# A change to a kernel

A Trainium2 kernel in Tile for eight cores. Each change is traced through the code before it is run; then its result is given, and at the end why.

## The inputs

From the reference program:

~~~python
D_MODEL = 1024
BATCH = 1
SEQ = 256
DEPTH = 2
CTX_LEN = 256
GRID_W = 64
POOL_GROUPS = 4
POOL_WINDOWS = (2, 4, 8, 16)
POOL_GROUP_DIM = 64
POOL_WIDTH = POOL_GROUPS * POOL_GROUP_DIM
NA_HEADS = 4
NA_HEAD_DIM = 64
NA_WIDTH = NA_HEADS * NA_HEAD_DIM
NA_WIN_ROWS = 8
NA_WIN_COLS = 16
NA_QCOLS = 16
NA_KCOLS = NA_QCOLS + NA_WIN_COLS
SGU_GROUPS = 4
SGU_GROUP_DIM = 64
SGU_WIDTH = SGU_GROUPS * SGU_GROUP_DIM
SGU_CHUNK = 128
MLA_HEADS = 4
MLA_Q_RANK = 256
MLA_KV_RANK = 128
MLA_NOPE_DIM = 64
MLA_ROPE_DIM = 32
MLA_V_DIM = 64
MLA_WIDTH = MLA_HEADS * MLA_V_DIM
MLA_SCALE = (MLA_NOPE_DIM + MLA_ROPE_DIM) ** -0.5
ROPE_BASE = 10000.0
ATTN_Q_BLOCK = 128
MIX_WIDTH = POOL_WIDTH + NA_WIDTH + SGU_WIDTH + MLA_WIDTH
IN_A = POOL_WIDTH
IN_B = 3 * NA_WIDTH
IN_C = 2 * SGU_WIDTH
IN_D = MLA_Q_RANK + MLA_KV_RANK + MLA_ROPE_DIM
OFF_B = IN_A
OFF_C = OFF_B + IN_B
OFF_D = OFF_C + IN_C
IN_WIDTH = OFF_D + IN_D
N_EXPERTS = 16
N_EXPERT_GROUPS = 4
TOP_K = 2
D_EXPERT = 256
~~~

The reference program's inputs, by name, type and shape, before any split over the cores:

~~~text
x: bfloat16 [1, 256, 1024]
c: bfloat16 [1, 1024]
ctx: bfloat16 [1, 256, 1024]
c_ctx: bfloat16 [1024]
ada_w: bfloat16 [2, 1024, 6144]
ada_b: bfloat16 [2, 6144]
norm1_g: bfloat16 [2, 1024]
norm2_g: bfloat16 [2, 1024]
w_in: bfloat16 [2, 1024, 1952]
w_out: bfloat16 [2, 1024, 1024]
pool_w: bfloat16 [2, 4, 64, 64]
pool_s: bfloat16 [2, 256]
na_rpb: bfloat16 [2, 4, 15, 31]
sgu_norm_g: bfloat16 [2, 256]
sgu_w: bfloat16 [2, 4, 128, 128]
sgu_b: bfloat16 [2, 4, 128]
mla_q_norm_g: bfloat16 [2, 256]
mla_w_uq: bfloat16 [2, 256, 384]
mla_kv_norm_g: bfloat16 [2, 128]
mla_w_ukv: bfloat16 [2, 128, 512]
router_w: bfloat16 [1024, 16]
router_b: bfloat16 [16]
moe_w_gate: bfloat16 [2, 16, 1024, 256]
moe_w_up: bfloat16 [2, 16, 1024, 256]
moe_w_down: bfloat16 [2, 16, 256, 1024]
final_g: bfloat16 [1024]
~~~

## The kernel

This version passes the check below. Parts that the changes do not touch are left out, as marked.

~~~python
import numpy as np
import ml_dtypes
import concourse.bass as bass
from concourse import mybir
BF = mybir.dt.bfloat16
HF = mybir.dt.float16
F32 = mybir.dt.float32
ACTF = mybir.ActivationFunctionType
ALU = mybir.AluOpType
AX = mybir.AxisListType
G8 = [list(range(8))]
EPS = 1e-6
# ... lines 13 to 66 left out
def kernel(tc, ins, outs):
# ... lines 68 to 79 left out
    V, S, P, T, Y = nc.vector, nc.scalar, nc.gpsimd, nc.tensor, nc.sync
    def act(out, in_, func, **kw):
        return nc.scalar.activation(out=out, in_=in_, func=func, **kw)
    import contextlib
    with contextlib.ExitStack() as es:
# ... lines 85 to 88 left out
        def t_(shape, dt, name, tag=None):
            return sb.tile(shape, dt, name=name, tag=tag) if tag else sb.tile(shape, dt, name=name)
        def w_(shape, dt, name):
            return wk.tile(shape, dt, name=name, tag=name)
# ... lines 93 to 95 left out
        def big(name):
            return pb.tile([128, 512], F32, name=name, tag="big")
        def small(name):
            return pz.tile([128, 512], F32, name=name, tag="small")
# ... lines 100 to 103 left out
        cst = t_([128, 512], BF, "cst")
        xrow = t_([64, 1024], BF, "xrow", tag="xrow")
        ada = [t_([128, 6144], BF, "ada0", tag="ada")]
# ... lines 107 to 112 left out
        idb, flip, mask = cst[:, 0:128], cst[:, 128:256], cst[:, 256:512]
# ... lines 114 to 126 left out
        def load_win_a(l, mid=None):
# ... lines 128 to 137 left out
        def load_win_b(l, mid=None):
# ... lines 139 to 159 left out
        ones = t_([128, 128], BF, "ones")
# ... lines 161 to 170 left out
        V.tensor_copy(out=cT[:], in_=psc[:])
        ce = t_([128, 2], F32, "ce")
        V.tensor_scalar(out=ce[:], in0=cT[:], scalar1=-80.0, scalar2=None, op0=ALU.max)
        act(ce[:], ce[:], ACTF.Exp, scale=-1.0)
        V.tensor_scalar(out=ce[:], in0=ce[:], scalar1=1.0, scalar2=None, op0=ALU.add)
        V.reciprocal(out=ce[:], in_=ce[:])
        sc = t_([128, 2], HF, "sc")
        V.tensor_tensor(out=sc[:], in0=cT[:], in1=ce[:], op=ALU.mult)
        vec = t_([128, 136], F32, "vec")
# ... lines 180 to 182 left out
        class Modulation:
            def __init__(self, l, c0, c1):
                self.l, self.c0, self.c1, self.n = l, c0, c1, c1 - c0
            def partial(self):
                l, c0, n = self.l, self.c0, self.n
                ps = small("psm")
                for o in range(n):
                    T.matmul(ps[:, 2 * o : 2 * o + 2], ada[l][:, 128 * (c0 + o) : 128 * (c0 + o) + 128], sc[:], start=True, stop=True)
                mine = w_([128, 96], F32, "mine")
                V.tensor_copy(out=mine[:, 0 : 2 * n], in_=ps[:, 0 : 2 * n])
                self.every = every = t_([128, 8, 96], F32, f"ev{l}{c0}", tag="ev")[:, :, 0 : 2 * n]
                with tc.collective(replica_groups=G8, shared_outs=[every], sems=1) as cc:
                    (recv,) = cc.sems
                    inc = cc.remote_dma_broadcast_einops(every, mine[:, 0 : 2 * n], remote_sem=recv, repeat="R p f -> S p R f")
                    cc.wait_inc(recv, inc, acquire=[every])
                    sent.append(cc.last_trigger)
            def finish(self):
                l, c0, c1, n = self.l, self.c0, self.c1, self.n
                red = w_([128, 96], F32, "red")
                V.tensor_reduce(out=red[:, 0 : 2 * n], in_=self.every.rearrange("p r c -> p c r"), axis=AX.X, op=ALU.add)
                V.tensor_tensor(
                    out=MOD[l][:, c0:c1, :],
                    in0=red[:, 0 : 2 * n].rearrange("p (m v) -> p m v", v=2),
                    in1=vec[:, 48 * l + c0 : 48 * l + c1].unsqueeze(2).to_broadcast([128, n, 2]),
                    op=ALU.add,
                )
                for which, A, gcol in ((1, A1, 96), (4, A2, 112)):
                    if c0 <= 8 * which < c1:
                        V.scalar_tensor_tensor(out=A[l][:], in0=MOD[l][:, 8 * which : 8 * which + 8, :], scalar=1.0,
                                               in1=vec[:, gcol + 8 * l : gcol + 8 * l + 8].unsqueeze(2).to_broadcast([128, 8, 2]), op0=ALU.add, op1=ALU.mult)
        def modv(l, which, v):
            return MOD[l][:, 8 * which : 8 * which + 8, v]
        mod_a = Modulation(0, 0, 16)
        def bc(ap, n=32):
            return ap.unsqueeze(2).to_broadcast([128, ap.shape[1], n])
        def inv_rms_a(x):
            sq = w_([128, 8, 32], BF, "sq")
            ms = small("ms")
            for hf in range(2):
                act(sq[:, 4 * hf : 4 * hf + 4], x[:, 4 * hf : 4 * hf + 4], ACTF.Square)
                for k in range(4 * hf, 4 * hf + 4):
                    T.matmul(ms[:, 0:32], ones[:], sq[:, k, :], start=(k == 0), stop=(k == 7))
            return ms
        def inv_rms_b(ms):
            lr = w_([128, 32], F32, "lr")
            act(lr[:], ms[:, 0:32], ACTF.Ln, scale=1.0 / 1024, bias=eps[:])
            act(lr[:], lr[:], ACTF.Exp, scale=-0.5)
            return lr[:].unsqueeze(1).to_broadcast([128, 8, 32])
# ... lines 231 to 238 stand in the diff
            def apply(self, out_h, out_f=None):
                t1 = self.t1
                V.tensor_tensor(out=t1[:], in0=t1[:], in1=self.lrb, op=ALU.mult)
                ready = V.tensor_tensor(out=out_h[:], in0=t1[:], in1=bc(self.b), op=ALU.add)
                if out_f is not None:
                    V.tensor_tensor(out=out_f[:], in0=t1[:], in1=bc(self.b), op=ALU.add)
# ... lines 245 to 260 left out
        xT = [t_([128, 8, 32], F32, f"xT{v}") for v in range(2)]
        XN, psx = [], []
        def plain(v):
            psx.append(pz.tile([128, 8, 32], BF, name=f"psx{v}", tag="small"))
            for k in range(8):
                T.transpose(psx[v][:, k, :], xrow[32 * v : 32 * v + 32, 128 * k : 128 * k + 128], idb[32 * v : 32 * v + 32, 32 * v : 32 * v + 32])
            lrb = inv_rms_b(inv_rms_a(psx[v]))
            act(xT[v][:], psx[v][:], ACTF.Copy)
            xb = w_([128, 8, 32], HF, "hb")
            ready.append(V.tensor_tensor(out=xb[:], in0=psx[v][:], in1=lrb, op=ALU.mult))
# ... lines 271 to 273 left out
        mod_a.partial()
        plain(1)
        psv = pz.tile([128, 96 + 40], BF, name="psv", tag="small")
        T.transpose(psv[:, 0:96], vr1[:], idb[0:96, 0:96])
        T.transpose(psv[:, 96:136], vr2[:], idb[0:40, 0:40])
        V.tensor_copy(out=vec[:], in_=psv[:])
# ... lines 280 to 286 stand in the diff
        Y.dma_start(out=u0[:], in_=ins["mla_w_uq"].rearrange("l (j p) c -> p (l j) c", p=128))
        ukv = t_([128, 2, 128], BF, "ukv")
        Y.dma_start(out=ukv[:], in_=ins["mla_w_ukv"].rearrange("l p c -> p l c"))
        rope = t_([128, 384], F32, "rope")
        Y.dma_start(out=rope[64:128], in_=rkq_d[bass.ds(s, 1)].rearrange("a p f -> (a p) f"))
        ropek, ropeq = rope[:, 0:256], rope[:, 256:384]
        BA = []
        def load_bias(l):
            ba = t_([128, 2, 4, 64], BF, f"biasa{l}")
            rp = ins["na_rpb"]
            for qr in range(4):
                base = l * 465 + (7 - qr) * 31 + 15 - 63
                src = bass.AP(rp.tensor if hasattr(rp, "tensor") else rp, base, [[1, 64], [31, 4], [1, 64]])
# ... lines 300 to 306 left out
        def load_ada(l, c0, c1):
            for c in range(c0, c1, 1024):
                paced(Y.dma_start(out=ada[l][:, c : c + 1024], in_=ins["ada_w"][l, :, c : c + 1024]))
        wo, wg, wu, wd = [], [], [], []
# ... lines 311 to 321 left out
        def load_up(l, e, gate=None):
            for t, nm in ((wg[l], "moe_w_gate"), (wu[l], "moe_w_up")):
                for kk in range(0, 8, 4):
                    q = Y.dma_start(out=t[:, e, kk : kk + 4], in_=ins[nm][l, e].rearrange("(k p) f -> p k f", p=128)[:, kk : kk + 4])
                    if gate is not None:
                        after(q, gate)
                        gate = None
# ... lines 329 to 333 left out
        def mid0():
            Y.dma_start(out=cst[:, 128:512], in_=cst_d[:, 128:512])
# ... lines 336 to 343 left out
        Y.dma_start(out=band[:], in_=band_d[bass.ds(pid, 1)].rearrange("a (k p) f -> p (a k) f", p=128))
# ... lines 345 to 347 left out
        Y.dma_start(out=sgub[64:128], in_=ins["sgu_b"].rearrange("l g q -> g l q").to_broadcast([64, 2, 128]))
        load_ada(0, 2048, 6144)
        rw0 = t_([128, 8, 16], BF, "rw0")
        rb0 = t_([64, 16], BF, "rb0")
        load_wo(0)
        Y.dma_start(out=rw0[:], in_=ins["router_w"].rearrange("(k p) e -> p k e", p=128))
        Y.dma_start(out=rb0[:], in_=ins["router_b"][:].unsqueeze(0).to_broadcast([64, 16]))
# ... lines 355 to 363 stand in the diff
            for b in range(4):
                P.tensor_copy(out=uq[:, :, 96 + 8 * b : 104 + 8 * b], in_=u0[:, :, 64 + 8 * (b ^ 1) : 72 + 8 * (b ^ 1)])
        sm = t_([128, 4], F32, "sm")
        wsT = t_([128, 2, 128], BF, "wsT")
        rw = t_([128, 8, 16], F32, "rw")
        rb = t_([64, 16], F32, "rb")
        def small_tables():
            pss_ = pz.tile([128, 4], BF, name="pssm", tag="small")
            T.transpose(pss_[64:128], smb[:], idb[0:4, 0:4])
            V.tensor_copy(out=sm[64:128], in_=pss_[64:128])
            pst = pz.tile([128, 256], BF, name="pst", tag="small")
            for l in range(2):
                T.transpose(pst[:, 128 * l : 128 * l + 128], ws0[:, l], idb)
            V.tensor_copy(out=wsT[:].rearrange("p l q -> p (l q)"), in_=pst[:])
        def make_bias(l):
            bo = t_([128, 256], BF, f"biaso{l}")
            pfl = pb.tile([128, 2, 4, 64], F32, name=f"pfl{l}", tag="big")
            T.matmul(pfl[:].rearrange("p a b c -> p (a b c)"), flip, BA[l][:].rearrange("p a b c -> p (a b c)"), start=True, stop=True)
            for hf in range(2):
                V.tensor_tensor(
                    out=bo[:].rearrange("p (b r z t) -> p z b r t", b=2, r=4, z=2)[:, hf],
                    in0=pfl[:, bass.ds(s, 1), 2 * hf : 2 * hf + 2].rearrange("p a b (r t) -> p (a b) r t", t=16),
                    in1=mask.rearrange("p (b r z t) -> p z b r t", b=2, r=4, z=2)[:, hf], op=ALU.add)
            return bo
        KEY = {}
        def keyset(l):
            KEY[l] = dict(
                kna=w_([64, 512], HF, "kna"), kml=w_([96, 512], HF, "kml"),
                vml=w_([128, 4, 64], HF, "vml"), tok=w_([128, 4, 128], HF, "tok"))
        QRY = {}
        class InProj:
            def __init__(self, l, v, hl):
                self.l, self.v, self.hl = l, v, hl
                self.c = slice(256 * v, 256 * v + 256)
# ... lines 398 to 406 stand in the diff
                for k in range(8):
                    T.matmul(pa[:, 0:256], W4[l][:, k, 256:384], self.nat(k), start=(k == 0), stop=(k == 7))
                self.sqk = w_([128, 256], BF, "sqk")
                act(self.sqk[:], pa[:, 0:256], ACTF.Square)
                self.ckg = w_([128, 256], HF, "ckg")
                if v == 0:
                    act(self.ckg[:], pa[:, 0:256], ACTF.Copy, scale=gqk[:, 4 + l : 5 + l])
                else:
                    V.tensor_scalar(out=self.ckg[:], in0=pa[:, 0:256], scalar1=gqk[:, 4 + l : 5 + l], scalar2=None, op0=ALU.mult)
            def cq(self):
                l = self.l
                hown = self.hown
                self.pc = pc = big("pc")
                for j in range(2):
                    for k in range(8):
                        T.matmul(pc[:, 128 * j : 128 * j + 128], W4[l][:, k, 128 * j : 128 * j + 128], hown[:, k, :], start=(k == 0), stop=(k == 7))
                self.sqq = w_([128, 256], BF, "sqq")
                act(self.sqq[:], pc[:, 0:256], ACTF.Square)
                self.cqg = w_([128, 2, 128], HF, "cqg")
                for j in range(2):
                    V.tensor_scalar(out=self.cqg[:, j], in0=pc[:, 128 * j : 128 * j + 128], scalar1=gqk[:, 2 * l + j : 2 * l + j + 1], scalar2=None, op0=ALU.mult)
            def keys_na(self):
                l, v, K, c = self.l, self.v, self.K, self.c
                pa_ = big("pb_")
                for k in range(8):
                    T.matmul(pa_[:, 256:512], W1[l][:, k, :], self.nat(k), start=(k == 0), stop=(k == 7))
                act(K["kna"][:, c], pa_[0:64, 256:512], ACTF.Copy)
                if v == 0:
                    r1, r2 = (w_([128, 256], F32, "se") for i in range(2))
                    V.tensor_tensor(out=r1[64:96], in0=pa_[64:96, 256:512], in1=ropek[64:96], op=ALU.mult)
# ... lines 437 to 455 left out
            def q_na(self):
                l, hown = self.l, self.hown
                self.pc = pc = big("pd_")
                for k in range(8):
                    T.matmul(pc[:, 256:384], W3[l][:, k, :], hown[:, k, :], start=(k == 0), stop=(k == 7))
                self.qna = w_([64, 128], HF, "qna")
                act(self.qna[:], pc[0:64, 256:384], ACTF.Copy, scale=0.125)
            def q_ml(self):
                l, v, sqq, cqg = self.l, self.v, self.sqq, self.cqg
                pq = small("pq")
                for j in range(2):
                    T.matmul(pq[:, 0:128], ones[:], sqq[:, 128 * j : 128 * j + 128], start=(j == 0), stop=(j == 1))
# ... lines 468 to 470 left out
                act(rq[:], pq[:, 0:128], ACTF.Ln, scale=1.0 / 256, bias=eps[:])
                act(rq[:], rq[:], ACTF.Exp, scale=-0.5, bias=lnm[:])
                self.qml = qml = w_([96, 128], HF, "qml")
                if v == 0:
                    V.tensor_tensor(out=qml[0:64], in0=pq[0:64, 128:256], in1=rq[0:64], op=ALU.mult)
                    rtq = w_([128, 128], F32, "rtq")
                    V.tensor_tensor(out=rtq[64:128], in0=rq[64:128], in1=ropeq[64:128], op=ALU.mult)
                    r3, r4 = w_([128, 128], F32, "r3"), w_([128, 128], F32, "r4")
                    V.tensor_tensor(out=r3[64:96], in0=pq[64:96, 128:256], in1=rtq[64:96], op=ALU.mult)
                    V.tensor_tensor(out=r4[64:96], in0=pq[96:128, 128:256], in1=rtq[96:128], op=ALU.mult)
                    P.tensor_tensor(out=qml[64:96], in0=r3[64:96], in1=r4[64:96], op=ALU.add)
                else:
                    V.tensor_tensor(out=qml[:], in0=pq[0:96, 128:256], in1=rq[0:96], op=ALU.mult)
            def sgu(self):
                l, pc, hown = self.l, self.pc, self.hown
                for k in range(8):
                    T.matmul(pc[:, 384:448], hown[:, k, :], WT[l][:, k, 128:192], start=(k == 0), stop=(k == 7))
                xs = t_([128, 192], F32, f"gx{l}{self.v}", tag=f"gx")
                V.tensor_scalar(out=xs[:], in0=pc[:, 256:448], scalar1=-7.5, scalar2=None, op0=ALU.max)
                self.xs = xs
            def gelu(self, step):
# ... lines 492 to 506 stand in the diff
                    act(sv[:], self.ge[:, 128:192], ACTF.Square, accum_out=ssv[:])
                    act(ssv[:], ssv[:], ACTF.Ln, scale=1.0 / 64, bias=eps[:])
                    act(ssv[:], ssv[:], ACTF.Exp, scale=-0.5)
                if step == 4:
                    self.vg = w_([128, 64], HF, "vg")
                    V.tensor_scalar(out=self.vg[:], in0=self.ge[:, 128:192], scalar1=self.ssv[:], scalar2=None, op0=ALU.mult)
            def tok(self, pool):
                l, v, K = self.l, self.v, self.K
                pk = small("pk")
                n = 128 if pool else 64
                for j in range(2):
                    for k in range(8):
                        T.matmul(pk[:, 128 * j : 128 * j + n], self.nat(k)[:, 128 * j : 128 * j + 128], WT[l][:, k, 0:n], start=(k == 0), stop=(k == 7))
                act(K["tok"][:, 2 * v : 2 * v + 2, 0:n], pk[:, 0:256].rearrange("p (j c) -> p j c", j=2)[:, :, 0:n], ACTF.Copy)
        def st(ap):
            return ap.rearrange("p (r t) -> p r t", t=16)
        class Attend:
            def __init__(self, v, q, kT, vt, bias):
                self.v, self.q, self.kT, self.vt, self.bias = v, q, kT, vt, bias
                self.n, self.c0 = (512, 0) if v == 0 else (256, 256)
            def scores(self, ps):
                self.ps = ps
                q, kT, n, c0 = self.q, self.kT, self.n, self.c0
                if self.bias is not None:
                    T.matmul(ps[:, 0:256], idb, self.bias[:], start=True, stop=False)
                    T.matmul(ps[:, 0:256], q, kT[:, 0:256], start=False, stop=True)
# ... lines 533 to 538 stand in the diff
                act(pr[:, 0:n], ps, ACTF.Exp, bias=nm[:], accum_out=rs[:])
                self.rs = rs
            def diag(self):
                rs = self.rs
                V.reciprocal(out=rs[:], in_=rs[:])
                self.dg = w4_([128, 128], HF, "dg")
                V.tensor_scalar(out=self.dg[:], in0=idb, scalar1=rs[:], scalar2=None, op0=ALU.mult)
            def turn(self):
                n = self.n
                pt = big("psT")
                for j in range(n // 128):
                    T.matmul(pt[:, 128 * j : 128 * j + 128], self.pr[:, 128 * j : 128 * j + 128], self.dg[:], start=True, stop=True)
                self.pts = pts = w_([128, 512], HF, "pts")
                half = n // 2
                act(pts[:, 0:half], pt[:, 0:half], ACTF.Copy)
                V.tensor_copy(out=pts[:, half:n], in_=pt[:, half:n])
            def values(self, dst):
                po = small("po")
                nt = self.n // 128
                for j in range(nt):
                    T.matmul(po[0:64, 0:128], self.vt[:, (self.c0 // 128) + j, 0:64], self.pts[:, 128 * j : 128 * j + 128], start=(j == 0), stop=(j == nt - 1))
                V.tensor_copy(out=dst, in_=st(po[0:64, 0:128]))
        BIAS = {}
        class Mix:
            def __init__(self, l, v, I):
# ... lines 564 to 566 left out
                self.na = Attend(v, I.qna[:], K["kna"], K["tok"], BIAS[l] if v == 0 else None)
                self.mla = Attend(v, I.qml[:], K["kml"], K["vml"], None)
            def dst(self, pair, off):
                return self.ml[off : off + 64, :, pair, :]
            def pool(self):
                l, v, K = self.l, self.v, KEY[self.l]
                self.pd = pd = small("pd")
                for hf in range(2):
                    T.matmul(pd[0:64, 0:128], K["tok"][:, 2 * v + hf, 64:128], band[:, hf, :], start=(hf == 0), stop=(hf == 1))
                self.dT = w_([64, 128], HF, "dT")
                act(self.dT[:], pd[0:64, 0:128], ACTF.Copy)
            def pool2(self):
                l, pd = self.l, self.pd
                T.matmul(pd[64:128, 128:256], poolw[:, l], self.dT[:], start=True, stop=True)
                V.tensor_scalar(out=self.dst(0, 64), in0=st(pd[64:128, 128:256]), scalar1=sm[64:128, l : l + 1], scalar2=None, op0=ALU.mult)
            def gating(self):
                l = self.l
                pm = small("pm")
                T.matmul(pm[64:128, 0:128], self.I.vg[:], wsT[:, l], start=True, stop=True)
                mx = w_([128, 128], F32, "mx")
                V.scalar_tensor_tensor(out=mx[64:128], in0=pm[64:128, 0:128], scalar=sm[64:128, 2 + l : 3 + l], in1=sgub[64:128, l], op0=ALU.mult, op1=ALU.add)
                V.tensor_tensor(out=self.dst(1, 64), in0=st(mx[64:128]), in1=st(self.I.ge[64:128, 0:128]), op=ALU.mult)
# ... lines 589 to 591 left out
                return mr
        def gated_add(x, ps, gate):
            tg = w_([128, 4, 32], F32, "tg")
            V.tensor_tensor(out=tg[:], in0=ps.rearrange("p (m t) -> p m t", t=32), in1=bc(gate), op=ALU.mult)
            V.tensor_tensor(out=x, in0=x, in1=tg[:], op=ALU.add)
# ... lines 597 to 603 stand in the diff
                for hf in range(2):
                    pw = small(f"pwo{hf}")
                    for m in range(4 * hf, 4 * hf + 4):
                        i = 0
                        for hh in range(4):
                            for pair in range(2):
                                T.matmul(pw[:, 32 * (m % 4) : 32 * (m % 4) + 32], wo[l][:, hh, pair, 128 * m : 128 * m + 128], mrv[:, hh, pair], start=(i == 0), stop=(i == 7))
                                i += 1
                    k = slice(4 * hf, 4 * hf + 4)
                    gated_add(xT[v][:, k], pw[:, 0:128], gate[:, k])
# ... lines 614 to 620 stand in the diff
                self.h2f = w_([128, 8, 32], F32, "h2f")
                self.ready = self.norm.apply(h2b, self.h2f)
                return gather_h(h2b, f"2{self.l}{v}", f"hg{v}", STR[v])
            def logits(self, dst):
                pl = small("plg")
                for k in range(8):
                    T.matmul(pl[0:32, 0:16], self.h2f[:, k, :], rw[:, k, :], start=(k == 0), stop=(k == 7))
                V.tensor_scalar(out=dst, in0=pl[0:32, 0:16], scalar1=-87.0, scalar2=None, op0=ALU.max)
        def route(scr, n):
            def g_(shape, name):
                return w_([64] + shape, F32, name)[0:n]
            act(scr, scr, ACTF.Exp, scale=-1.0)
            V.tensor_scalar(out=scr, in0=scr, scalar1=1.0, scalar2=None, op0=ALU.add)
            V.reciprocal(out=scr, in_=scr)
            bs = g_([4, 2, 2], "bs")
            V.tensor_tensor(out=bs.rearrange("p g a b -> p (g a b)"), in0=scr, in1=rb[0:n], op=ALU.add)
# ... lines 637 to 644 left out
            V.tensor_tensor(out=t1, in0=t1, in1=t2, op=ALU.add)
            gm = g_([1], "gm")
            sel = g_([4, 4], "sel")
            V.tensor_tensor(out=sel, in0=bs.rearrange("p g a b -> p g (a b)"), in1=t2.unsqueeze(2).to_broadcast([n, 4, 4]), op=ALU.is_ge)
# ... lines 649 to 652 left out
            V.tensor_tensor(out=sel, in0=sel, in1=t1.unsqueeze(2).to_broadcast([n, 4, 4]), op=ALU.mult)
            V.tensor_reduce(out=gm, in_=self_, axis=AX.X, op=ALU.add)
            V.reciprocal(out=gm, in_=gm)
            V.tensor_scalar(out=self_, in0=self_, scalar1=gm, scalar2=None, op0=ALU.mult)
            dgt = t_([64, 16, 32], HF, f"dgt{n}", tag="dgt")
            for v in range(n // 32):
                r = slice(32 * v, 32 * v + 32)
                V.tensor_tensor(out=dgt[r], in0=self_[r].unsqueeze(2).to_broadcast([32, 16, 32]),
                                in1=idb[r, r].unsqueeze(1).to_broadcast([32, 16, 32]), op=ALU.mult)
            return dgt
        def route_send(dgt, nv):
            gsnd = t_([128, 8, 2, 64], HF, f"gsnd{nv}", tag="gsnd")
            for v in range(nv):
                r = slice(32 * v, 32 * v + 32)
                pg = small("pgb")
                T.matmul(pg[:], ones[r, :], dgt[r].rearrange("p e t -> p (e t)"), start=True, stop=True)
                act(gsnd[:, :, v], pg[:].rearrange("p (r f) -> p r f", r=8), ACTF.Copy)
            grc = t_([128, 8, 2, 64], HF, f"grc{nv}", tag="grc")
            f = 64 * nv
            if nv == 2:
                a2a(grc[:].rearrange("p r v f -> p r (v f)"), gsnd[:].rearrange("p r v f -> p r (v f)"), None)
            else:
                a2a(grc[:, :, 0], gsnd[:, :, 0], None)
            return [grc[:, :, v] for v in range(nv)]
        class Up:
            def __init__(self, l, hal2, e, hid):
                self.l, self.h, self.e, self.hid = l, hal2, e, hid
            def mm(self, w, name, ps=None, fs=range(2)):
                ps = big(name) if ps is None else ps
                for f in fs:
# ... lines 683 to 690 stand in the diff
                act(se[:], se[:], ACTF.Exp, scale=-1.0, bias=c40[:])
                act(se[:], se[:], ACTF.Ln, bias=1.0)
                self.sg = w_([128, 512], BF, "sg")
                act(self.sg[:], se[:], ACTF.Exp, scale=-1.0)
            def up(self, fs=range(2)):
                self.U = self.mm(wu[self.l], "pu_", None if 0 in fs else self.U, fs)
            def mul(self):
# ... lines 698 to 703 stand in the diff
                V.tensor_tensor(out=q, in0=q, in1=grc[:, :, 32 * e : 32 * e + 32].unsqueeze(1).to_broadcast([128, 2, 8, 32]), op=ALU.mult)
        def moe_down(l, v, hid, mid=None):
            ys = [t_([128, 8, 4, 32], BF, f"ys{i}_{l}{v}", tag=f"ys{i}") for i in range(2)]
            yr = [t_([128, 8, 128], BF, f"yr{i}_{l}{v}", tag=f"yr{i}") for i in range(2)]
            with tc.collective(replica_groups=G8, shared_outs=[yr[0][:], yr[1][:]], sems=2, stream=STR[v]) as cc:
                for half in range(2):
                    for mp in range(2):
                        py2 = big("py2")
                        for mi in range(2):
                            m = 4 * half + 2 * mp + mi
                            for j in range(4):
                                T.matmul(py2[:, 256 * mi : 256 * mi + 256], wd[l][:, j // 2, j % 2, 128 * m : 128 * m + 128], hid[:, j, :], start=(j == 0), stop=(j == 3))
                        dsty = ys[half][:, :, 2 * mp : 2 * mp + 2, :].rearrange("p r m t -> p m r t")
                        srcy = py2[:].rearrange("p (m r t) -> p m r t", m=2, t=32)
                        if mp == 0:
                            act(dsty, srcy, ACTF.Copy)
                        else:
                            V.tensor_copy(out=dsty, in_=srcy)
                    inc = cc.remote_dma_broadcast_einops(yr[half][:], ys[half][:].rearrange("p r m t -> p r (m t)"), remote_sem=cc.sems[half], rearrange="R p S f -> S p R f")
                    cc.wait_inc(cc.sems[half], inc, acquire=[yr[half][:]])
# ... lines 724 to 732 stand in the diff
                k = slice(4 * half, 4 * half + 4)
                gated_add(xT[v][:, k], pys[:, 0:128], gate[:, k])
        def modulated(v):
            hl = t_([128, 8, 8, 32], HF, f"h1_0{v}", tag=f"h1{v}")
            for k in range(8):
                d = hl[:, k].rearrange("p r t -> p (r t)")
                x_ = XN[v][:, k].rearrange("p r t -> p (r t)")
                if k in (1, 4, 6):
                    act(d, x_, ACTF.Identity, scale=A1[0][:, k, v : v + 1], bias=MOD[0][:, k, v : v + 1])
# ... lines 742 to 834 stand in the diff
        load_bias(1)
        for i in load_win_a(1):
            paced(i)
        load_win_b(1)
        load_wo(1)
        o1.logits(scr[32:64])
        dgt = route(scr[:], 64)
        u1_.mul()
        v0_ = Up(0, hal1, 0, hid1)
        v1_ = Up(0, hal1, 1, hid1)
        v0_.gate()
# ... lines 846 to 867 stand in the diff
        hb = w_([128, 8, 32], HF, "hb")
        n0.apply(hb)
        H0 = gather_h(hb, "10", "h10", "lat")
        resid(0, 1, yr1)
        n1 = Norm(xT[1], A1[1][:, :, 1], modv(1, 0, 1))
        n1.stats()
# ... lines 874 to 880 left out
        i0 = InProj(1, 0, H0)
        i1 = InProj(1, 1, H1)
        i0.ckv()
        i0.halve()
        i0.cq()
        i0.keys_na()
# ... lines 887 to 951 stand in the diff
        fin = t_([64, 1024], BF, "fin", tag="xrow")[0:32]
        act(fin[:, 0:512], po[0][0:32], ACTF.Copy, scale=fr[:])
        V.tensor_scalar(out=fin[:, 512:1024], in0=po[1][0:32], scalar1=fr[:], scalar2=None, op0=ALU.mult)
        fall = [t_([128, (12, 8)[i], 512], BF, f"fall{i}", tag=("ada", "wd")[i])[0:32, 0:8] for i in range(2)]
        with tc.collective(replica_groups=G8, shared_outs=fall, sems=2, stream="lat") as cc:
# ... lines 957 to 962 left out
~~~

## The check

Each version is built for the chip and then run in the instruction-level simulator with its race detector on. The run must end, and the outputs must be finite and agree with the reference within bounds. A version can fail by a data race, a semaphore race, a deadlock, NaN or inf, wrong values, a read of memory that it has not written, or a refusal by the build. The simulator fills memory that was never written with NaN and refuses most reads of bytes that still belong to an earlier tile. Tile gives a tile its slot at its first write; tiles of one tag take their slots in the order in which the code first writes them, while other ready work may be reordered; a deadlock over slots is found when the kernel is built. The race detector takes semaphore waits and drains, with what follows from them, as order. Queue order serves between TensorE's matmuls and transposes, except in the row-tile case below; on another engine it does not order a compute instruction's write after an earlier compute instruction's read, whatever the distance. It also counts as data races, when nothing orders them, two engines on one PSUM bank and 32-partition quadrant, reads included; two matmuls from different row tiles of one tiling mode into one bank and quadrant; and two Pool instructions in which different Q7 cores both read or both write the same 16 partitions, the cores being counted from each operand's start partition. A wait on an engine's compute instruction covers its earlier compute instructions. Most reads of SBUF or PSUM bytes last written under another tensor's name are refused, padding included.

## Change 1, to the kernel above

~~~diff
--- before.py
+++ after.py
@@ -231,8 +231,10 @@
         class Norm:
             def __init__(self, x, a, b):
                 self.x, self.a, self.b = x, a, b
-            def stats(self):
+            def stats(self, mid=None):
                 self.ms = inv_rms_a(self.x)
+                if mid is not None:
+                    mid()
                 self.t1 = w_([128, 8, 32], F32, "t1")
                 V.tensor_tensor(out=self.t1[:], in0=self.x[:], in1=bc(self.a), op=ALU.mult)
                 self.lrb = inv_rms_b(self.ms)
@@ -280,7 +282,6 @@
         psmb = pz.tile([128, 6], BF, name="psgb", tag="small")
         T.transpose(psmb[:], g_r[:], idb[0:6, 0:6])
         gqk = t_([128, 6], F32, "gqk")
-        V.tensor_copy(out=gqk[:], in_=psmb[:])
         after(win_a[1], ready[0])
         after(win_a[2], ready[1])
         u0 = t_([128, 4, 96], BF, "uq0")
@@ -355,9 +356,10 @@
         moe_tiles(0)
         load_up(0, 0)
         mod_a.finish()
-        pfill = small("fill")
-        for _ in range(6):
-            T.matmul(pfill[:], ones[:], ada[0][:, 0:512], start=True, stop=True)
+        def warm(n):
+            pfill = small("fill")
+            for _ in range(n):
+                T.matmul(pfill[:], ones[:], cst[:], start=True, stop=True)
         uq = t_([128, 4, 128], BF, "uq")
         def query_tables():
             P.tensor_copy(out=uq[:, :, 0:96], in_=u0[:])
@@ -398,9 +400,9 @@
                 self.K = KEY[l]
             def nat(self, k):
                 return self.hl[:, k].rearrange("p r t -> p (r t)")
-            def halve(self):
+            def halve(self, eng=V):
                 self.hown = hown = w_([128, 8, 128], HF, "hown")
-                V.tensor_copy(out=hown[:].rearrange("p k (r t) -> p k r t", t=16), in_=self.hl[:, :, :, bass.ds(s * 16, 16)])
+                eng.tensor_copy(out=hown[:].rearrange("p k (r t) -> p k r t", t=16), in_=self.hl[:, :, :, bass.ds(s * 16, 16)])
             def ckv(self):
                 l, v = self.l, self.v
                 self.pa = pa = big("pa")
@@ -492,15 +494,16 @@
                 if step == 0:
                     z, xs = t_([128, 192], F32, f"gz{self.l}{self.v}", tag="gz"), self.xs
                     self.z, self.ge = z, w_([128, 192], F32, "ge")
-                    V.scalar_tensor_tensor(out=z[:], in0=xs[:], scalar=0.044715, in1=xs[:], op0=ALU.mult, op1=ALU.mult)
-                    V.scalar_tensor_tensor(out=z[:], in0=z[:], scalar=1.0, in1=xs[:], op0=ALU.add, op1=ALU.mult)
+                    P.tensor_tensor(out=z[:], in0=xs[:], in1=xs[:], op=ALU.mult)
+                    P.tensor_scalar(out=z[:], in0=z[:], scalar1=0.044715, scalar2=1.0, op0=ALU.mult, op1=ALU.add)
+                    P.tensor_tensor(out=z[:], in0=z[:], in1=xs[:], op=ALU.mult)
                 if step == 1:
                     z = self.z
                     act(z[:], z[:], ACTF.Exp, scale=-1.5957691216057308)
                     act(z[:], z[:], ACTF.Ln, bias=1.0)
                     act(z[:], z[:], ACTF.Exp, scale=-1.0)
                 if step == 2:
-                    V.tensor_tensor(out=self.ge[:], in0=self.xs[:], in1=self.z[:], op=ALU.mult)
+                    P.tensor_tensor(out=self.ge[:], in0=self.xs[:], in1=self.z[:], op=ALU.mult)
                 if step == 3:
                     sv, self.ssv = w_([128, 64], F32, "sv"), w_([128, 1], F32, "ssv")
                     ssv = self.ssv
@@ -533,6 +536,9 @@
                     T.matmul(ps[:, 256:512], q, kT[:, 256:512], start=True, stop=True)
                 else:
                     T.matmul(ps, q, kT[:, c0 : c0 + n], start=True, stop=True)
+                self.softmax(ps)
+            def softmax(self, ps):
+                n = self.n
                 nm, rs = w4_([128, 1], F32, "nm"), w4_([128, 1], F32, "rs")
                 V.tensor_reduce(out=nm[:], in_=ps, axis=AX.X, op=ALU.max, negate=True)
                 self.pr = pr = w4_([128, 512], HF, "pr")
@@ -597,7 +603,7 @@
         class Owner:
             def __init__(self, l, v, mr):
                 self.l, self.v, self.mr = l, v, mr
-            def project(self, mid=None):
+            def project(self, mid=None, mid2=None):
                 l, v = self.l, self.v
                 mrv = self.mr[:].rearrange("p (s h) a t -> p h a s t", s=2)
                 gate = modv(l, 2, v)
@@ -614,7 +620,7 @@
                 if mid is not None:
                     mid()
                 self.norm = Norm(xT[v], A2[l][:, :, v], modv(l, 3, v))
-                self.norm.stats()
+                self.norm.stats(mid2)
             def send(self):
                 v = self.v
                 h2b = w_([128, 8, 32], HF, "h2b")
@@ -683,8 +689,8 @@
                     for k in range(8):
                         T.matmul(ps[:, 256 * f : 256 * f + 256], w[:, self.e, k, 128 * f : 128 * f + 128], self.h[:, k].rearrange("p r t -> p (r t)"), start=(k == 0), stop=(k == 7))
                 return ps
-            def gate(self):
-                self.G = self.mm(wg[self.l], "pg")
+            def gate(self, fs=range(2)):
+                self.G = self.mm(wg[self.l], "pg", None if 0 in fs else self.G, fs)
             def silu(self):
                 se = w_([128, 512], F32, "sil")
                 act(se[:], self.G[:], ACTF.Relu, bias=c40[:])
@@ -698,6 +704,15 @@
                 V.tensor_tensor(out=self.sg[:], in0=self.G[:], in1=self.sg[:], op=ALU.mult)
                 e = self.e
                 V.tensor_tensor(out=self.hid[:, 2 * e : 2 * e + 2, :].rearrange("p f t -> p (f t)"), in0=self.U[:], in1=self.sg[:], op=ALU.mult)
+            def mul_g(self):
+                V.tensor_tensor(out=self.sg[:], in0=self.G[:], in1=self.sg[:], op=ALU.mult)
+            def weigh_g(self, grc):
+                e = self.e
+                q = self.sg[:].rearrange("p (f r t) -> p f r t", f=2, t=32)
+                V.tensor_tensor(out=q, in0=q, in1=grc[:, :, 32 * e : 32 * e + 32].unsqueeze(1).to_broadcast([128, 2, 8, 32]), op=ALU.mult)
+            def mul_u(self, fs=range(2)):
+                e, a, b = self.e, 256 * fs[0], 256 * fs[-1] + 256
+                V.tensor_tensor(out=self.hid[:, 2 * e + fs[0] : 2 * e + fs[-1] + 1, :].rearrange("p f t -> p (f t)"), in0=self.U[:, a:b], in1=self.sg[:, a:b], op=ALU.mult)
             def weigh(self, grc):
                 e = self.e
                 q = self.hid[:, 2 * e : 2 * e + 2, :].rearrange("p f (r t) -> p f r t", t=32)
@@ -724,9 +739,9 @@
                     if half == 0 and mid is not None:
                         mid()
             return yr
-        def resid(l, v, yr):
+        def resid(l, v, yr, halves=range(2)):
             gate = modv(l, 5, v)
-            for half in range(2):
+            for half in halves:
                 pys = small("pys")
                 for r in range(8):
                     T.matmul(pys[:, 0:128], idb, yr[half][:, r, :], start=(r == 0), stop=(r == 7))
@@ -742,93 +757,104 @@
                 else:
                     V.tensor_scalar(out=d, in0=x_, scalar1=A1[0][:, k, v : v + 1], scalar2=MOD[0][:, k, v : v + 1], op0=ALU.mult, op1=ALU.add)
             return hl
+        def final_diag():
+            dG = t_([128, 8, 128], BF, "dG", tag="w1_0")
+            P.tensor_tensor(out=dG[:], in0=idb.unsqueeze(1).to_broadcast([128, 8, 128]), in1=vec[:, 128:136].unsqueeze(2).to_broadcast([128, 8, 128]), op=ALU.mult)
+            return dG
         def hid_(l, v):
             return w_([128, 4, 256], BF, "hid")
         keyset(0)
         i0 = InProj(0, 0, modulated(0))
+        V.tensor_copy(out=gqk[:], in_=psmb[:])
         i0.ckv()
         i0.halve()
         rope_cols(0)
         query_tables()
+        i1 = InProj(0, 1, modulated(1))
+        i1.halve(P)
         i0.cq()
-        i1 = InProj(0, 1, modulated(1))
         i0.keys_na()
         i1.ckv()
         i0.keys_ml()
         i0.q_ml()
         i1.keys_na()
+        BIAS[0] = make_bias(0)
         i0.q_na()
+        i0.sgu()
+        i0.gelu(0)
         i1.keys_ml()
-        BIAS[0] = make_bias(0)
+        i0.gelu(1)
+        i0.gelu(2)
         m0 = Mix(0, 0, i0)
         m0.na.scores(big("psS")[:])
-        i0.sgu()
         m0.mla.scores(big("psS")[:])
+        i1.cq()
+        i0.gelu(3)
+        i0.gelu(4)
         i0.tok(True)
         m0.na.diag()
-        i0.gelu(0)
-        i0.gelu(1)
+        m0.mla.diag()
+        m0.na.turn()
         i1.tok(True)
-        m0.na.turn()
-        m0.mla.diag()
         m0.mla.turn()
+        mod_b = Modulation(0, 16, 48)
+        mod_b.partial()
         small_tables()
         m0.pool()
-        i0.gelu(2)
-        i0.gelu(3)
         m0.na.values(m0.dst(0, 0))
-        i0.gelu(4)
-        mod_b = Modulation(0, 16, 48)
-        mod_b.partial()
+        m0.gating()
+        m0.pool2()
         m0.mla.values(m0.dst(1, 0))
-        m0.pool2()
-        m0.gating()
         mr0 = m0.send()
-        i1.halve()
-        i1.cq()
         i1.q_ml()
+        i1.q_na()
+        i1.sgu()
         mod_b.finish()
+        i1.gelu(0)
+        i1.gelu(1)
+        i1.gelu(2)
         o0 = Owner(0, 0, mr0)
-        o0.project(i1.q_na)
+        m1 = Mix(0, 1, i1)
+        psc_ = [big("psS"), big("psS")]
+        def ctx_scores():
+            T.matmul(psc_[0][:, 0:256], m1.mla.q, m1.mla.kT[:, 256:512], start=True, stop=True)
+            T.matmul(psc_[1][:, 0:256], m1.na.q, m1.na.kT[:, 256:512], start=True, stop=True)
+        o0.project(ctx_scores, lambda: warm(2))
         hal0 = o0.send()
         load_up(0, 1, o0.ready)
         load_down(0)
-        m1 = Mix(0, 1, i1)
-        m1.mla.scores(big("psS")[:, 0:256])
-        m1.na.scores(big("psS")[:, 0:256])
-        i1.sgu()
-        i1.gelu(0)
-        i1.gelu(1)
+        m1.mla.softmax(psc_[0][:, 0:256])
+        m1.na.softmax(psc_[1][:, 0:256])
+        i1.gelu(3)
+        i1.gelu(4)
         m1.mla.diag()
         m1.na.diag()
         V.tensor_copy(out=rw[:], in_=rw0[:])
         V.tensor_copy(out=rb[:], in_=rb0[:])
         scr = w_([64, 16], F32, "scr")
-        i1.gelu(2)
-        i1.gelu(3)
-        i1.gelu(4)
+        warm(2)
         m1.mla.turn()
         m1.na.turn()
         m1.pool()
-        o0.logits(scr[0:32])
         hid0, hid1 = hid_(0, 0), hid_(0, 1)
         u0_ = Up(0, hal0, 0, hid0)
         u1_ = Up(0, hal0, 1, hid0)
-        u0_.gate()
+        u0_.gate((0,))
         m1.mla.values(m1.dst(1, 0))
         m1.pool2()
         m1.gating()
         m1.na.values(m1.dst(0, 0))
         mr1 = m1.send()
+        u0_.gate((1,))
         u0_.silu()
+        o0.logits(scr[0:32])
         u0_.up()
-        u1_.gate()
         u0_.mul()
         o1 = Owner(0, 1, mr1)
-        o1.project(lambda: u1_.up((0,)))
+        o1.project(lambda: u1_.gate((0,)), lambda: u1_.gate((1,)))
         hal1 = o1.send()
-        u1_.up((1,))
         u1_.silu()
+        u1_.up()
         ada.append(t_([128, 6144], BF, "ada1", tag="ada"))
         load_ada(1, 0, 6144)
         after(bulk[-6], o1.ready)
@@ -846,22 +872,22 @@
         v0_.silu()
         v0_.up()
         gr = route_send(dgt, 2)
+        v1_.gate()
         v0_.mul()
+        v1_.silu()
+        v1_.up()
+        v1_.mul()
         mod_c = Modulation(1, 0, 48)
         mod_c.partial()
-        v1_.gate()
-        v1_.silu()
-        v1_.up()
-        BIAS[1] = make_bias(1)
         u0_.weigh(gr[0])
         u1_.weigh(gr[0])
         yr0 = moe_down(0, 0, hid0)
-        v1_.mul()
         v0_.weigh(gr[1])
         v1_.weigh(gr[1])
         rope_cols(1)
         keyset(1)
         mod_c.finish()
+        BIAS[1] = make_bias(1)
         yr1 = moe_down(0, 1, hid1, lambda: resid(0, 0, yr0))
         n0 = Norm(xT[0], A1[1][:, :, 0], modv(1, 0, 0))
         n0.stats()
@@ -887,65 +913,75 @@
         i0.keys_ml()
         i0.q_ml()
         i0.q_na()
+        i0.sgu()
+        i0.gelu(0)
+        i0.tok(True)
         i1.ckv()
         i1.keys_na()
+        i0.gelu(1)
+        i0.gelu(2)
         i1.keys_ml()
         m0 = Mix(1, 0, i0)
         m0.na.scores(big("psS")[:])
-        i0.sgu()
         m0.mla.scores(big("psS")[:])
-        i0.tok(True)
+        i0.gelu(3)
+        i0.gelu(4)
+        i1.tok(False)
         m0.na.diag()
-        i0.gelu(0)
-        i0.gelu(1)
-        i1.tok(False)
+        m0.mla.diag()
         m0.na.turn()
-        m0.mla.diag()
+        m0.pool()
         m0.mla.turn()
-        m0.pool()
-        i0.gelu(2)
-        i0.gelu(3)
         m0.na.values(m0.dst(0, 0))
-        i0.gelu(4)
+        m0.gating()
+        m0.pool2()
         m0.mla.values(m0.dst(1, 0))
-        m0.pool2()
-        m0.gating()
         mr0 = m0.send()
+        dG = final_diag()
         o0 = Owner(1, 0, mr0)
-        o0.project()
+        o0.project(None, lambda: warm(5))
         hal0 = o0.send()
         scr = w_([64, 16], F32, "scr")
         o0.logits(scr[0:32])
+        warm(2)
         dgt = route(scr[0:32], 32)
         hid0 = hid_(1, 0)
         u0_ = Up(1, hal0, 0, hid0)
         u1_ = Up(1, hal0, 1, hid0)
         u0_.gate()
         u0_.silu()
-        u0_.up()
-        gr = route_send(dgt, 1)
-        u0_.mul()
         u1_.gate()
         u1_.silu()
-        u1_.up()
-        u0_.weigh(gr[0])
-        u1_.mul()
-        u1_.weigh(gr[0])
+        gr = route_send(dgt, 1)
+        u0_.mul_g()
+        u0_.up()
+        u1_.up((0,))
+        u1_.up((1,))
+        u1_.mul_g()
+        u0_.weigh_g(gr[0])
+        u0_.mul_u()
+        u1_.weigh_g(gr[0])
+        u1_.mul_u((0,))
+        u1_.mul_u((1,))
         yr0 = moe_down(1, 0, hid0)
-        resid(1, 0, yr0)
-        x = xT[0]
+        gate = modv(1, 5, 0)
         sq = w_([128, 8, 32], BF, "sq")
         tf = w_([128, 8, 32], HF, "tf")
+        ms = small("msf")
+        po = [big("pof") for _ in range(2)]
         for hf in range(2):
             k = slice(4 * hf, 4 * hf + 4)
-            act(sq[:, k], x[:, k], ACTF.Square)
-            V.tensor_tensor(out=tf[:, k], in0=x[:, k], in1=bc(vec[:, 128 + 4 * hf : 132 + 4 * hf]), op=ALU.mult)
-        ms = small("msf")
-        po = [big("pof") for _ in range(2)]
-        for k in range(8):
-            T.matmul(ms[0:32, 0:1], sq[:, k, :], ones[:, 0:1], start=(k == 0), stop=(k == 7))
-        for k in range(8):
-            T.matmul(po[k // 4][0:32, 128 * (k % 4) : 128 * (k % 4) + 128], tf[:, k, :], idb, start=True, stop=True)
+            pys = small("pys")
+            for r in range(8):
+                T.matmul(pys[:, 0:128], idb, yr0[hf][:, r, :], start=(r == 0), stop=(r == 7))
+            tg = w_([128, 4, 32], F32, "tg")
+            V.tensor_tensor(out=tg[:], in0=pys[:, 0:128].rearrange("p (m t) -> p m t", t=32), in1=bc(gate[:, k]), op=ALU.mult)
+            V.tensor_tensor(out=tf[:, k], in0=xT[0][:, k], in1=tg[:], op=ALU.add)
+            act(sq[:, k], tf[:, k], ACTF.Square)
+            for j in range(4 * hf, 4 * hf + 4):
+                T.matmul(po[hf][0:32, 128 * (j % 4) : 128 * (j % 4) + 128], tf[:, j, :], dG[:, j], start=True, stop=True)
+            for j in range(4 * hf, 4 * hf + 4):
+                T.matmul(ms[0:32, 0:1], sq[:, j, :], ones[:, 0:1], start=(j == 0), stop=(j == 7))
         fr = w_([32, 1], F32, "fr")
         act(fr[:], ms[0:32, 0:1], ACTF.Ln, scale=1.0 / 1024, bias=eps[0:32])
         act(fr[:], fr[:], ACTF.Exp, scale=-0.5)
~~~

### Trace

1. The hunks, in order.
- `Norm.stats` gains `mid`, run after the `ms` matmuls.
- The `gqk` copy moves from just after the `psmb` transpose to after `modulated(0)`; this lengthens a "small" hold.
- The `fill` block becomes `warm(n)`: n matmuls from `ones` and `cst` into a "small" bank.
- `halve` takes an engine; `i1.halve(P)` uses it.
- `gelu` steps 0 and 2 go from V to P: `z`, `xs`, `ge`, each [128,192] F32.
- `scores` is split into `scores` and `softmax`.
- `project` gets `mid2`; `Up.gate` gets `fs`; `mul_g`, `weigh_g`, `mul_u` are new; `resid` gets `halves`.
- `final_diag` adds `dG` [128,8,128] BF under tag "w1_0", written by P.
- Both layer schedules are reordered, and the tail folds `resid` into the final norm.

2. `V.tensor_copy(out=gqk[:], in_=psmb[:])` now follows `modulated(0)`. Does a reader of `gqk` come first? The readers are `ckv` and `cq`, and `i0.ckv()` is the next line. Among the printed lines between old and new places, no "small" tile is first written: `mod_a.finish` uses SBUF only, and the `fill` tile is gone. The old position had `fill` as the next "small" tile. Closed.

3. `warm` reads `cst[:]`, all 512 columns. `idb` is columns 0:128 and was used by earlier transposes; `mid0` loads 128:512 under the same tensor. `ones` is written before. The output is a 512-column F32 bank. Its n matmuls overwrite each other on TensorE with one 128-row tile, where queue order serves. Nothing reads `pfill`. Closed.

4. Slots of "small" while a hook runs. In `stats`, `ms` is held and `warm` takes a second slot. The passing code held `pd` from `pool` to `pool2` while `values` took another, so at least two exist. In the tail, `ms` and the second `pys` also make two. Closed.

5. Slots of "big". The passing code held `v1_` G and U through `make_bias` and `moe_down`, so at least three exist. In layer 1, u0.G and u1.G are held, then u0.U is written third and u1.U fourth. `u0_.mul_g()` comes before `u0_.up()`; with `silu` earlier, it frees u0.G before u1.U needs a slot. The two `psc_` tiles are freed by `softmax`, before `m1.mla.turn`. No cycle appears.

6. SBUF tags. `r1, r2 = (w_([128, 256], F32, "se") for i in range(2))` and `hid0, hid1` show two slots in the work pool. `hown` has i0 and i1 live together, two. `sg` in layer 1 has u0 and u1, two. "gx" and "gz": i0 last reads them in `gelu(2)`, before `i1.sgu()`, so even one slot suffices. Closed.

7. Is `pc` right in `sgu`? `q_na` sets `self.pc` to `pd_` and fills 256:384; `sgu` fills 384:448 and reads 256:448. Both layers call `q_na` immediately before `sgu`. `m1 = Mix(0, 1, i1)` comes after both `i1.q_ml` and `i1.q_na`, so `qml` and `qna` exist. Closed.

8. Values of the split MoE. Old: hid = U·sg, times the route weight. New: sg times the weight, then times U, with as many BF roundings. `mul_u((0,))` for e=1 takes U[:,0:256] into hid[:,2:3], and `mul_u((1,))` takes 256:512 into hid[:,3:4]. The split `gate((0,))`, `gate((1,))` writes disjoint column groups: the second `first_mm` clears bits, not data, as the Trainium skill's PSUM page says, and the first group is already complete. Closed.

9. The tail. `dG[p,k,c]` = idb[p,c]·vec[p,128+k]. The matmul of `tf[:, j, :]` with `dG[:, j]` gives x·gamma transposed, [32,128], into `po[hf]`. Previously gamma went into `tf`. `vec` came from a BF transpose, so gamma in BF loses nothing. `sq` reads `tf`, now x itself. `ms` stays open from j=0 to 7 in its own bank. `dG` is fully written under its own name before use. Closed.

10. gelu values. Old z = (0.044715·x² + 1)·x. New: x², then ·0.044715 + 1, then ·x. Same formula. All operands are SBUF; the GPSIMD bar on PSUM is kept because `xs` was copied out by V. Closed.

11. New Pool instructions against an existing one. The printed line that starts off partition 0 is `P.tensor_tensor(out=qml[64:96], in0=r3[64:96], in1=r4[64:96], op=ALU.add)`. Cores are counted from the operand start, so core 0 has partitions 64-79 and core 1 has 80-95. A Pool operand over 0:128 gives partitions 64-79 to core 4 and 80-95 to core 5. The check counts different cores both reading or both writing the same 16 partitions as a race. It names partitions, and a read pair counts too, so different bytes do not excuse it. Is each such pair ordered by a wait?

12. Passing code first: `query_tables` writes `uq` over 0:128 on P. `q_ml` presumably consumes `uq` through TensorE in the left-out lines 468 to 470, then V makes `r3`, then P adds. That chain orders the pair. The gelu work was on V, so it made no pair.

13. New pair one: `i1.halve(P)` reads `hl` and writes `hown` over 0:128. Its only consumers are `i1.cq`, `i1.q_na` and `i1.sgu`, all after `i0.q_ml()`. The add in `i0.q_ml` waits on V's `r3` and `r4`, which wait on TensorE's `pq` and on `rtq`. Nothing in that printed chain needs i1's `hown`. The Trainium skill's GPSIMD page says consecutive Pool instructions are no barrier between cores. Core 0 could start the add while core 4 is still copying. Left-out `keys_ml` lines could add a wait, but none is visible.

14. New pair two: after the add in `i0.q_ml`, `i0.gelu(0)` runs `P.tensor_tensor(out=z[:], in0=xs[:], in1=xs[:], ...)`. It waits on V's `xs`, from `pc` of `q_na` and `sgu`. Those need `hown` and weights, not `qml`. The first reader of `qml` is `m0.mla.scores`, later. V's work between includes `make_bias`, which waits on `pfl`. So core 0 writes `qml` partitions 64-79 and core 4 writes `z` partitions 64-79 with no printed wait between. Layer 1 repeats it: `i0.q_ml()`, `i0.q_na()`, `i0.sgu()`, `i0.gelu(0)`.

15. Engine registers: `bass.ds(s * 16, 16)` on P needs `s` usable on that engine. Its definition is left out, so nothing rests on it.

16. Weighing. Slots, values and reads close. Steps 13 and 14 leave Pool pairs with shifted core numbering and no visible wait, three times over. The forecast is a data race, met first in layer 0 around `i0.q_ml`. What stays uncertain is an unseen wait in the left-out lines or one that the builder adds between Pool instructions.

Verdict before the run: it fails with a data race (chance of passing: 39 in 100).

### Result

The version passed the check.

## Why change 1 passed

A near version read memory that it had not written, or went out of bounds:

~~~text
concourse.bass_interp.WorkerFailure: Worker process crashed during simulation: 1 (exit code 1), 2 (exit code 1), 3 (exit code 1), 4 (exit code 1), 5 (exit code 1), 6 (exit code 1), 7 (exit code 1), 8 (exit code 1)
Worker 1 raised RuntimeError: Attempt to read data for sbuf tensor gqk_268 (id: 41) accessed memory that's uninitialized
(The other workers' errors are in this exception's `raised`, and on stderr.)
~~~

From that version to this one:

~~~diff
--- before.py
+++ after.py
@@ -766,9 +766,9 @@
         keyset(0)
         i0 = InProj(0, 0, modulated(0))
+        V.tensor_copy(out=gqk[:], in_=psmb[:])
         i0.ckv()
         i0.halve()
         rope_cols(0)
         query_tables()
-        V.tensor_copy(out=gqk[:], in_=psmb[:])
         i1 = InProj(0, 1, modulated(1))
         i1.halve(P)
~~~

The easiest place to break was the late copy out of PSUM. The change removes `V.tensor_copy(out=gqk[:], in_=psmb[:])` from just after the `psmb` transpose and puts it after `modulated(0)`. The first reader is inside the next call, `i0.ckv()`: with `v == 0` it runs `act(self.ckg[:], pa[:, 0:256], ACTF.Copy, scale=gqk[:, 4 + l : 5 + l])`. Tile takes dependencies from the order in which the code writes instructions, so a reader waits for a writer only if the writer stands earlier.

Here the copy stands one line before `i0.ckv()`. In the near version it stood after `query_tables()`, hence after the `ckv` and its read. That read had no earlier writer to wait for, and the message says that `gqk_268` "accessed memory that's uninitialized". Moving that one line is the only difference. The rule comes from the code order and the message.

The new Pool work drew no report. `i1.halve(P)` writes `hown`, `gelu(0)` writes `z`, and the add in `q_ml` writes `qml`: three separate tiles. No printed wait orders them, and the check names partitions, so separate tiles alone do not excuse the pairs; why no report came is not shown.

On a chip. No chip run of this version is shown, and a pass in the simulator leaves that open.

The trace in hindsight. Step 16 went wrong: it forecast a data race, and none was reported. Step 11 reads the check as it is printed, which names partitions and counts two reads or two writes. Steps 13 and 14 show only that no wait is printed; Tile builds the waits of this kernel, so that does not show that none exists. The core numbering itself was right: core 0 on partitions 64-79 in the add, core 4 in a full-height operand. The missing printed wait was also correctly observed. What does not follow is a reported race, and the pass shows none was reported; whether an order that Tile built decided it, or the detector did not count these pairs, the run does not show.

Step 2 was right and held the real answer: it found the `gqk` reader and the copy one line before it. The last step named an unseen or added wait as its uncertainty and still leaned to the race.

To carry over. When an initialising copy is moved later, find the first call that reads its tile and check that the copy is written before that call. For Pool instructions with shifted core numbering, look for what orders the pair, and where the printed code cannot show it, leave the race open rather than forecast it.
